# A change to a kernel

A Trainium2 kernel in Tile. Each change is traced through the code before it is run; then its result is given, and at the end why.

## The inputs

From the reference program:

~~~python
D_MODEL = 1024
BATCH = 1
SEQ = 512
DEPTH = 2
GRID_W = 64
EPS = 1e-6
S5_WIDTH = D_MODEL // 2
S5_GROUP = 16
S5_GROUPS = S5_WIDTH // S5_GROUP
S5_STATE = 64
S5_MAX_RE = -1e-4
HEAD_DIM = 64
N_Q_HEADS = (D_MODEL // 2) // HEAD_DIM
N_KV_HEADS = 2
Q_PER_KV = N_Q_HEADS // N_KV_HEADS
ATTN_WIDTH = N_Q_HEADS * HEAD_DIM
KV_WIDTH = N_KV_HEADS * HEAD_DIM
ROPE_AXIS_DIM = HEAD_DIM // 2
ROPE_FREQS = ROPE_AXIS_DIM // 2
ROPE_BASE = 10000.0
Q_BLOCK = 128
HYB_IN = S5_WIDTH + ATTN_WIDTH + 2 * KV_WIDTH
HYB_OUT = S5_WIDTH + ATTN_WIDTH
LRU_WIDTH = D_MODEL
LRU_HEADS = 16
LRU_BLOCK = LRU_WIDTH // LRU_HEADS
CONV_WIDTH = 4
CONV_LEFT = 2
LRU_C = 8.0
D_FF = 4 * D_MODEL
N_EVEN = (DEPTH + 1) // 2
N_ODD = DEPTH // 2
kernel_name = "hybrid_s5_gqa_rglru_encoder"
~~~

The reference program's inputs, by name, type and shape:

~~~text
x: float32 [1, 512, 1024]
c: float32 [1, 1024]
norm_w: float32 [2, 2, 1024]
ada_w: float32 [2, 1024, 6144]
ada_b: float32 [2, 6144]
mlp_w1: float32 [2, 1024, 4096]
mlp_w2: float32 [2, 4096, 1024]
final_norm_w: float32 [1024]
hyb_w_in: float32 [1, 1024, 1280]
s5_lam_re: float32 [1, 2, 32, 64]
s5_lam_im: float32 [1, 2, 32, 64]
s5_log_dt: float32 [1, 2, 32]
s5_b_re: float32 [1, 2, 32, 64, 16]
s5_b_im: float32 [1, 2, 32, 64, 16]
s5_c_re: float32 [1, 2, 32, 16, 64]
s5_c_im: float32 [1, 2, 32, 16, 64]
s5_d: float32 [1, 512]
s5_glu_w: float32 [1, 512, 512]
s5_glu_b: float32 [1, 512]
attn_q_norm: float32 [1, 64]
attn_k_norm: float32 [1, 64]
hyb_w_out: float32 [1, 1024, 1024]
rec_w_in: float32 [1, 1024, 2048]
rec_conv_w: float32 [1, 4, 1024]
rec_conv_b: float32 [1, 1024]
rec_ra_w: float32 [1, 2, 16, 64, 64]
rec_ra_b: float32 [1, 2, 1024]
rec_ix_w: float32 [1, 2, 16, 64, 64]
rec_ix_b: float32 [1, 2, 1024]
rec_lam: float32 [1, 2, 1024]
rec_w_out: float32 [1, 1024, 1024]
~~~

## The kernel

This version passes the check below. Parts that the changes do not touch are left out, as marked.

~~~python
import math
from contextlib import ExitStack
import numpy as np
import concourse.bacc as _bacc
import concourse.bass as bass
import concourse.tile as tile
from concourse import bass_utils, mybir
from concourse._compat import with_exitstack
F32 = mybir.dt.float32
F32R = mybir.dt.float32r
I32 = mybir.dt.int32
AF = mybir.ActivationFunctionType
ALU = mybir.AluOpType
AX = mybir.AxisListType
PSUM = bass.MemoryType.PSUM
P = 128
D = 1024
UNITS = 5
STEPS = ((2, 2),) * 5 + ((2, 1),) + ((0, 0),) * 2
SUMMED = (4, 5)
PREP_V = (2,)
EARLY, FIN = (0, 0, 2), (3, 4)
HK_HYB = ((12, 6), (16, 7))
HK_MLP = ((11, 6), (11, 6))
HK_RG = ((10, 5), (12, 6))
HK_OUT = ((7, 5), (1, 1))
MAGIC = 12582912.0
EPS = 1e-6
_COLS = {}
def _layout():
    off = 0
    for name, n in (
        ("c", 8), ("nw", 32), ("ab", 96), ("fnw", 8), ("glub", 4), ("cw", 32), ("cb", 8),
        ("rab", 16), ("ixb", 16), ("lam", 16), ("s5d", 16), ("lr", 32), ("li", 32), ("ldt", 32),
        ("qn", 64), ("kn", 64), ("qns", 64), ("kns", 64),
    ):
        _COLS[name] = (off, n)
        off += n
    return off
NCOL = _layout()
_CONST = {"ident": (0, 128), "cos": (128, 256), "sin": (384, 256), "dmask": (640, 64), "tmask": (704, 4), "kidx": (708, 64)}
NCONST = 772
LINE = 128
ROUNDED = ("hyb", "att", "s5", "out", "mlp")
XP = 640
class Kern:
    def __init__(self, ctx, tc):
        self.ctx = ctx
        self.tc = tc
        self.nc = tc.nc
        self.uid = 0
        self.pt = {}
        self.rounded = []
        self.hold = self.sel = None
        self.hooks = []
    def pool(self, ctx, name, bufs=1, **kw):
        pool = ctx.enter_context(self.tc.tile_pool(name=name, bufs=bufs, reuse_waits="tile", **kw))
        if name in ROUNDED:
            self.rounded.append(pool)
        return pool
    def nm(self, s):
        self.uid += 1
        return f"{s}_{self.uid}"
    def tl(self, pool, tag, shape, dt=F32, bufs=None):
        kw = {} if bufs is None else {"bufs": bufs}
        n = math.prod(shape[1:])
        full = -(-n // LINE) * LINE
        if full == n or not any(pool is q for q in self.rounded):
            return pool.tile(shape, dt, tag=tag, name=self.nm(tag), **kw)
        t = pool.tile([shape[0], full], dt, tag=tag, name=self.nm(tag), **kw)[:, 0:n]
        return t if len(shape) == 2 else t.rearrange("p (a b) -> p a b", b=shape[2])
    def weights(self, ctx, raw, split, cols=1024, **kw):
        self.hi_eng = self.lo_eng = None
        self.wp = self.pool(ctx, "wp", **kw)
        self.WR, self.WH, self.WC = raw, split, cols
    def banks(self, ctx, **tags):
        pool = self.pool(ctx, "pp", space=PSUM)
        for tag, n in tags.items():
            self.pt[tag] = (pool, n)
    def psum(self, tag="ps"):
        pool, n = self.pt[tag]
        return self.tl(pool, tag, [P, 512], bufs=n)
    def bank(self):
        tag = self.rot[self.ri % len(self.rot)]
        self.ri += 1
        return self.psum(tag)
    def rotate(self, tags):
        self.rot, self.ri = tags, 0
    def setup(self, cols, consts):
        nc, ctx = self.nc, self.ctx
        G, V = nc.gpsimd, nc.vector
# ... lines 92 to 95 left out
        self.hp = self.pool(ctx, "hp")
# ... lines 97 to 100 left out
        ct = self.cp.tile([P, NCOL], F32, tag="cols", name="cols_sb")
        nc.sync.dma_start(ct, cols)
        kt = self.cp.tile([P, NCONST], F32, tag="consts", name="consts_sb")
# ... lines 104 to 108 left out
        self.ones = self.cp.tile([P, 1], F32, tag="ones", name="ones")
        nc.vector.memset(self.ones, 1.0)
        self.quarter = self.cp.tile([P, 1], F32, tag="quarter", name="quarter")
        nc.vector.memset(self.quarter, math.pi / 2)
        self.sel = self.cp.tile([P, 32], F32, tag="sel", name="sel")
        self.glubh = self.cp.tile([P, 4], F32, tag="glubh", name="glubh")
        nc.vector.tensor_scalar(self.glubh, self.col["glub"], 0.5, None, op0=ALU.mult)
    def s5_params(self, sp, tp):
        nc = self.nc
        V = D = nc.vector
        W = 32
        lrin, li, ldt = self.col["lr"], self.col["li"], self.col["ldt"]
        def t(tag, w=W, dt=F32):
            return self.tl(tp, "sm_" + tag, [P, w], dt)
# ... lines 123 to 150 left out
        def reduce(a, n):
            D.tensor_scalar(n, a, 0.15915494309189535, MAGIC, op0=ALU.mult, op1=ALU.add)
            D.tensor_scalar(n, n, MAGIC, None, op0=ALU.subtract)
            for c in (c1, c2, c3):
                D.scalar_tensor_tensor(a, n, -c, a, op0=ALU.mult, op1=ALU.add)
            D.tensor_scalar(a, a, -pi, pi, op0=ALU.max, op1=ALU.min)
        def sincos(co, si, a, n):
            reduce(a, n)
            nc.vector.scalar_tensor_tensor(n, a, -1.0, a, op0=ALU.mult, op1=ALU.min)
            D.tensor_scalar(n, n, math.pi / 2, None, op0=ALU.add)
            nc.scalar.activation(si, a, AF.Sin)
            nc.scalar.activation(co, n, AF.Sin)
# ... lines 163 to 217 left out
            def b4(x):
                return x[:, sl].unsqueeze(2).to_broadcast([P, 16, 4])
# ... lines 220 to 247 left out
    def s5_units(self, sp):
        V = self.nc.gpsimd
        self.s5c, self.s5cd, self.s5u = [], [], {}
        for i in range(UNITS):
            pair = [sp.tile([P, 4, 2, 5, 16], F32, tag=f"s5c{i}{j}", name=f"s5c{i}{j}") for j in range(2)]
            for t in pair:
                V.memset(t.rearrange("p x g s c -> p (x g s c)"), 0.0)
            self.s5c.append(pair)
        self.s5dc = [sp.tile([P, 4, 64], F32, tag=f"s5dc{i}", name=f"s5dc{i}") for i in range(3)]
    def s5_direct(self, sp):
        for i in range(2):
            t = sp.tile([P, 4, 2, 64], F32, tag=f"s5cd{i}", name=f"s5cd{i}")
            self.nc.gpsimd.memset(t.rearrange("p x g n -> p (x g n)"), 0.0)
            self.s5cd.append(t)
    def s5_prep(self, tp, pg, d, bc_dram, eng):
        nc, s5 = self.nc, self.s5
        A = nc.scalar
# ... lines 265 to 269 left out
        def cprod(outr, outi, n, first, second, third, fourth):
            for out, (a1, b1), (a2, b2) in ((outr, first, second), (outi, third, fourth)):
                tmp = self.tl(tp, "s5ptmp", [P, 4, 5, 16], bufs=2)[:, :, 0:n]
                eng.tensor_tensor(out, a1[:, xs].unsqueeze(3).to_broadcast([P, 4, n, 16]),
                                  b1.unsqueeze(2).to_broadcast([P, 4, n, 16]), op=ALU.mult)
                eng.tensor_tensor(tmp, a2[:, xs].unsqueeze(3).to_broadcast([P, 4, n, 16]),
                                  b2.unsqueeze(2).to_broadcast([P, 4, n, 16]), op=ALU.mult)
                eng.tensor_tensor(out, out, tmp, op=ALU.add)
# ... lines 278 to 302 left out
    def s5_phase(self, sp, pg, d, eng):
        er = self.tl(sp, "s5er", [P, 4, 128], bufs=2)
        ei = self.tl(sp, "s5ei", [P, 4, 128], bufs=2)
        c, s = (t[:, d, pg % 2 * 4:pg % 2 * 4 + 4] for t in self.tabs)
        A = self.nc.scalar
        A.copy(er[:, :, 63:127], c)
        A.copy(ei[:, :, 63:127], s)
        A.copy(er[:, :, 0:63], c[:, :, 63:0:-1])
        A.mul(ei[:, :, 0:63], s[:, :, 63:0:-1], -1.0)
        ni = self.tl(sp, "s5ni", [P, 4, 128], bufs=2)
        A.mul(ni[:, :, 0:127], ei[:, :, 0:127], -1.0)
        return er, ei, ni
    def s5_lag(self, tp, pg, mats, d):
        nc = self.nc
        V = nc.vector
# ... lines 318 to 340 left out
    def s5_states(self, sp, pg, d, er, ei, ut):
        nc = self.nc
        V = nc.vector
# ... lines 344 to 372 left out
    def s5_turn(self, pg, d, er, ei, ni, vr, vi, eng, py):
# ... lines 374 to 381 left out
        V = self.nc.vector
# ... lines 383 to 410 left out
    def s5_ut(self, sp, sz):
        nc = self.nc
        ps = self.psum("p5")
        for x in range(4):
            nc.tensor.transpose(ps[:, x * 128:(x + 1) * 128], sz[:, x * 2:x * 2 + 2].rearrange("p g t c -> p (g t c)"), self.ident)
        ut = self.tl(sp, "s5ut", [P, 4, 128], bufs=2)
        nc.scalar.copy(ut.rearrange("p x j -> p (x j)"), ps)
        return ut
    def split(self, hi, lo, src, eng=None, lo_eng=None):
        nc = self.nc
        if eng is nc.gpsimd:
            nc.gpsimd.tensor_scalar(hi, src, 1.0, 0.0, op0=ALU.mult, op1=ALU.add)
        else:
            nc.scalar.copy(hi, src)
        (lo_eng or nc.vector).tensor_tensor(lo, src, hi.bitcast(F32), op=ALU.subtract)
    def wraw(self):
        return self.tl(self.wp, "wr", [P, self.WC], bufs=self.WR)
    def wtile(self, src, pool=None):
        nk, ncol = src.shape[0] // P, src.shape[1]
        n = nk * ncol
        raw = self.wraw()[:, 0:n]
        hi, lo = (self.tl(pool or self.wp, t, [P, self.WC], F32R, bufs=1 if pool else self.WH)[:, 0:n] for t in ("wh", "wl"))
        v = lambda t: t.rearrange("p (a n) -> p a n", a=nk)
        with self.tc.issue_after(self.hold.ins) if self.hold else ExitStack():
            self.wdma = self.nc.sync.dma_start(v(raw), src.rearrange("(a p) n -> p a n", p=P))
        self.split(hi, lo, raw, self.hi_eng, self.lo_eng)
        return v(hi), v(lo)
    def mm3(self, out, wh, wl, xh, xl, first, last):
        mm = self.nc.tensor.matmul
        mm(out, wh, xh, start=first, stop=False)
        mm(out, wh, xl, start=False, stop=False)
        mm(out, wl, xh, start=False, stop=last)
    def manual(self):
        return self.tc.manual_schedule(engines={mybir.EngineType.PE})
    def tick(self):
        if self.hooks:
            self.hooks[0][0] -= 1
            if self.hooks[0][0] <= 0:
                self.hooks.pop(0)[1]()
    def flush(self):
        while self.hooks:
            self.hooks.pop(0)[1]()
    def chunk(self, outs, hi, lo, act, c, kk, tok, first, last, lead=lambda o: True, a0=0):
        mm = self.nc.tensor.matmul
        for o, out in enumerate(outs):
            sl = slice(o * P, (o + 1) * P)
            for a in range(a0, a0 + kk):
                xh, xl = (t[:, tok] for t in act[c * kk + a])
                wh, wl = hi[:, a, sl], lo[:, a, sl]
                mm(out, wh, xh, start=first and a == a0 and lead(o), stop=False, skip_group_check=True)
                mm(out, wh, xl, start=False, stop=False, skip_group_check=True)
                mm(out, wl, xh, start=False, stop=last and a == a0 + kk - 1, skip_group_check=True)
                self.tick()
    def lin_steps(self, ps, w, act, col0, order=None):
        nt = len(ps)
        kk = 8 // nt
        chunks = list(range(len(act) // kk)) if order is None else order
        for i, c in enumerate(chunks):
            hi, lo = self.wtile(w[c * kk * P:(c + 1) * kk * P, col0:col0 + nt * P])
            self.chunk(ps, hi, lo, act, c, kk, slice(0, 512), i == 0, i == len(chunks) - 1)
            yield
    def lin(self, w, act, col0, nt=4, order=None):
        ps = [self.bank() for _ in range(nt)]
        for _ in self.lin_steps(ps, w, act, col0, order):
            pass
        return ps
    def lin_half(self, w, act, col0, nt, order=None, fresh=False):
# ... lines 478 to 480 left out
        for hf in range(2):
# ... lines 482 to 485 left out
            for i, c in enumerate(chunks):
                if hf == 0:
                    ws.append(self.wtile(w[c * kk * P:(c + 1) * kk * P, col0:col0 + nt * P]))
                self.chunk(outs, *ws[i], act, c, kk, slice(hf * 256, hf * 256 + 256), i == 0, i == len(chunks) - 1,
                           lambda o: o % 2 == 0)
            yield outs
    def mm3_tok(self, out, xh, xl, wh, wl, first, last):
        mm = self.nc.tensor.matmul
        mm(out, xh, wh, start=first, stop=False, skip_group_check=True)
        mm(out, xh, wl, start=False, stop=False, skip_group_check=True)
        mm(out, xl, wh, start=False, stop=last, skip_group_check=True)
    def s5_in(self, win, u, half, sz):
        ps = [self.psum(("p5", "ps")[half]) for _ in range(2)]
# ... lines 499 to 510 left out
    def cact(self):
        nc = self.nc
        c = self.col["c"]
        th = self.tl(self.cp, "cth", [P, 8])
        nc.scalar.activation(th, c, AF.Tanh, scale=0.5)
        ca = self.cp.tile([P, 8], F32, tag="cact", name="cact")
        nc.vector.scalar_tensor_tensor(ca, th, 1.0, c, op0=ALU.add, op1=ALU.mult)
        nc.vector.tensor_scalar(ca, ca, 0.5, None, op0=ALU.mult)
        self.ca = ca
        self.mod = {}
    def ada(self, pool, aw, l, q, tag):
        nc = self.nc
        acc = self.tl(pool, "acc", [P, 1024], bufs=1)
        for k in range(8):
            raw = self.wraw()
            nc.sync.dma_start(raw, aw[l, k * 128:(k + 1) * 128, q * 1024:(q + 1) * 1024])
            if k == 0:
                nc.vector.tensor_scalar(acc, raw, self.ca[:, 0:1], None, op0=ALU.mult)
            else:
                nc.vector.scalar_tensor_tensor(acc, raw, self.ca[:, k:k + 1], acc, op0=ALU.mult, op1=ALU.add)
        part = self.tl(pool, "accs", [P, 32], bufs=2)
        for i in range(2):
# ... lines 533 to 535 left out
        ps = self.psum(tag)
        for i in range(4):
            nc.tensor.matmul(ps[i * 32:i * 32 + 32, 0:8], self.sel, part[:, i::4], start=True, stop=True)
        m = self.cp.tile([P, 8], F32, tag=f"mod{l}{q}", name=f"mod{l}{q}")
        o = l * 48 + q * 8
        nc.vector.tensor_tensor(m, ps[:, 0:8], self.col["ab"][:, o:o + 8], op=ALU.add)
        if q in (1, 4):
            o = l * 16 + (q // 3) * 8
            nc.vector.scalar_tensor_tensor(m, m, 1.0, self.col["nw"][:, o:o + 8], op0=ALU.add, op1=ALU.mult)
        self.mod[(l, q)] = m
    def ada_half(self, aw, l, q, half, tag, eng=None, acc=None, raws=None, trn=None):
        nc = self.nc
        acc = self.tl(self.sp, "nacc", [P, 512]) if acc is None else acc()
        c0 = q * 1024 + half * 512
        for k in range(8):
            raw = raws()
            self.adma = nc.scalar.dma_start(raw, aw[l, k * 128:(k + 1) * 128, c0:c0 + 512])
            if k == 0:
                (eng or nc.vector).tensor_scalar(acc, raw, self.ca[:, 0:1], None, op0=ALU.mult)
            elif eng:
                eng.tensor_scalar(raw, raw, self.ca[:, k:k + 1], None, op0=ALU.mult)
                eng.tensor_tensor(acc, acc, raw, op=ALU.add)
            else:
                nc.vector.scalar_tensor_tensor(acc, raw, self.ca[:, k:k + 1], acc, op0=ALU.mult, op1=ALU.add)
        def finish():
            ps = self.psum(tag)
            if trn:
                tr = raws()
                nc.vector.transpose(tr, acc)
                part = trn()
                nc.vector.reduce_sum(part, tr.rearrange("p (a i) -> p a i", i=32), axis=AX.X)
                for i in range(4):
                    nc.tensor.matmul(ps[i * 32:i * 32 + 32, 0:4], self.sel, part[:, i::4], start=True, stop=True)
            else:
                for k in range(4):
                    nc.tensor.matmul(ps[:, k:k + 1], acc[:, k * 128:(k + 1) * 128], self.ones, start=True, stop=True)
            if half == 0:
                self.mod[(l, q)] = self.cp.tile([P, 8], F32, tag=f"mod{l}{q}", name=f"mod{l}{q}")
            m = self.mod[(l, q)][:, half * 4:half * 4 + 4]
            o = l * 48 + q * 8 + half * 4
            nc.vector.tensor_tensor(m, ps[:, 0:4], self.col["ab"][:, o:o + 4], op=ALU.add)
            if q in (1, 4):
                o = l * 16 + (q // 3) * 8 + half * 4
                nc.vector.scalar_tensor_tensor(m, m, 1.0, self.col["nw"][:, o:o + 4], op0=ALU.add, op1=ALU.mult)
        return finish
    def ada_load(self, aw, cb):
        raws = []
        for k in range(8):
            raw = self.tl(self.ap, "actb" if k % 2 else "acta", [P, 2, 256], bufs=8)
            c0 = cb * 256
            self.nc.sync.dma_start(raw, aw[0, k * P:(k + 1) * P, 0:2048].rearrange("p (q n) -> p q n", q=2)[:, :, c0:c0 + 256])
            raws.append(raw)
        return raws
    def ada_block(self, pool, raws, cb, ps, direct=()):
        nc = self.nc
        acc = self.tl(pool, "pexp", [P, 512], bufs=3)
        flat = [raw.rearrange("p q n -> p (q n)") for raw in raws]
        for k in range(8):
            if k in direct:
                for i in range(4):
                    nc.tensor.matmul(ps[:, i:i + 1], flat[k][:, i * P:(i + 1) * P], self.ca[:, k:k + 1],
                                     start=k == direct[0] and i == 0, stop=False, skip_group_check=True)
            elif k == 0:
                nc.vector.tensor_scalar(acc, flat[k], self.ca[:, 0:1], None, op0=ALU.mult)
            else:
                nc.vector.scalar_tensor_tensor(acc, flat[k], self.ca[:, k:k + 1], acc, op0=ALU.mult, op1=ALU.add)
        for i in range(4):
            nc.tensor.matmul(ps[:, i:i + 1], acc[:, i * P:(i + 1) * P], self.ones, start=not direct and i == 0, stop=True, skip_group_check=True)
        m = self.tl(self.cp, f"modb{cb}", [P, 4])
        ab = self.col["ab"].rearrange("p (q n) -> p q n", n=8)[:, 0:2, cb * 2:cb * 2 + 2]
        nc.vector.tensor_tensor(m.rearrange("p (q n) -> p q n", q=2), ps[:, 0:4].rearrange("p (q n) -> p q n", q=2), ab, op=ALU.add)
        nc.vector.scalar_tensor_tensor(m[:, 2:4], m[:, 2:4], 1.0, self.col["nw"][:, cb * 2:cb * 2 + 2], op0=ALU.add, op1=ALU.mult)
        return m
    def rsqrt(self, pool, src, n, div, tag):
        nc = self.nc
        V = nc.vector
        x = self.tl(pool, tag + "x", [P, n])
        y = self.tl(pool, tag + "y", [P, n])
        a = self.tl(pool, tag + "a", [P, n])
        V.tensor_scalar(x, src, 1.0 / div, EPS, op0=ALU.mult, op1=ALU.add)
        nc.scalar.activation(y, x, AF.Sqrt)
        V.reciprocal(y, y)
        V.tensor_tensor(a, y, y, op=ALU.mult)
        V.scalar_tensor_tensor(a, a, -0.5, x, op0=ALU.mult, op1=ALU.mult)
        V.scalar_tensor_tensor(y, a, 1.5, y, op0=ALU.add, op1=ALU.mult)
        return y
    def rstd_bc(self, h, tag):
        nc = self.nc
        acc = self.tl(self.sp, "nacc", [P, 512])
        for k in range(8):
            if k == 0:
                nc.scalar.activation(acc, h[k], AF.Square)
                continue
            sq = self.tl(self.sp, "nt", [P, 512], bufs=2)
# ... lines 630 to 639 left out
    def norm_tile(self, h, bc, s, sh):
        nc = self.nc
        t = self.tl(self.sp, "nt", [P, 512], bufs=2)
        nc.vector.scalar_tensor_tensor(t, h, s, bc, op0=ALU.mult, op1=ALU.mult)
        hi = self.tl(self.ap, "acta", [P, 512], F32R, bufs=8)
        lo = self.tl(self.ap, "actb", [P, 512], F32R, bufs=8)
        nc.scalar.activation(hi, t, AF.Identity, bias=sh)
        self.last = nc.vector.scalar_tensor_tensor(lo, t, sh, hi.bitcast(F32), op0=ALU.add, op1=ALU.subtract)
        return hi, lo
    def square_add(self, h, k, halves):
        nc = self.nc
        if k == 0:
            self.acc = self.tl(self.sp, "nacc", [P, 512])
        for hf in halves:
            sl = slice(hf * 256, hf * 256 + 256)
            if k == 0:
                nc.scalar.activation(self.acc[:, sl], h[:, sl], AF.Square)
                continue
            sq = self.tl(self.sp, "sq", [P, 256], bufs=2)
            nc.scalar.activation(sq, h[:, sl], AF.Square)
            nc.vector.tensor_tensor(self.acc[:, sl], self.acc[:, sl], sq, op=ALU.add)
    def square_part(self, h, hf):
        sq = self.tl(self.sp, "sq", [P, 256], bufs=2)
        self.nc.scalar.activation(sq, h[:, hf * 256:hf * 256 + 256], AF.Square)
        return sq
    def rstd_half(self, bc, hf, sqs):
        nc = self.nc
        o = bc[:, hf * 256:hf * 256 + 256]
        src = [self.acc[:, hf * 256:hf * 256 + 256]] + sqs
        for t in range(2):
            for i, x in enumerate(src):
                nc.tensor.matmul(o[:, t:t + 1], x[:, t * P:t * P + P], self.ones, start=i == 0, stop=i == len(src) - 1)
        return self.rsqrt(self.sp, o[:, 0:2], 2, float(D), f"nr{hf}")
    def rstd_spread(self, bc, hf, y):
        o = bc[:, hf * 256:hf * 256 + 256]
        for t in range(2):
            self.nc.tensor.matmul(o[:, t * P:(t + 1) * P], y[:, t:t + 1].to_broadcast([P, P]), self.ident, start=True, stop=True)
        return o
    def boundary(self, groups, w, act, h, upd, s=None, sh=None, out=None, order=None, side=(), pools=None, tags=("acta", "actb"),
                 wts=None, pre=(), pn=("pn", "pn"), hk=((11, 6), (11, 6))):
        nc = self.nc
# ... lines 681 to 694 left out
        def finish(hf, rs):
            sl = slice(hf * 256, hf * 256 + 256)
            ov = out.rearrange("(a p) n -> p a n", p=P)
            pr = [self.tl(self.ap, "acta", [P, 2, 256], bufs=8) for _ in range(4)]
            for j in range(4):
                for a in range(2):
                    k = 2 * j + a
                    nc.vector.scalar_tensor_tensor(pr[j][:, a], h[k][:, sl], self.col["fnw"][:, k:k + 1], rs, op0=ALU.mult, op1=ALU.mult)
                nc.sync.dma_start(ov[:, 2 * j:2 * j + 2, sl], pr[j])
        def norm(hf, rs):
            sl = slice(hf * 256, hf * 256 + 256)
            for k in range(8):
                if hf == 0:
                    u[k] = tuple(self.tl(q, tag, [P, 512], F32R, bufs=8) for q, tag in zip(pools or (self.ap, self.ap), tags))
                hi, lo = (z[:, sl] for z in u[k])
                if k % 2 == 0:
                    tt = self.tl(self.sp, "nt", [P, 512], bufs=2)
                t = tt[:, k % 2 * 256:k % 2 * 256 + 256]
                nc.vector.scalar_tensor_tensor(t, h[k][:, sl], s[:, k:k + 1], rs, op0=ALU.mult, op1=ALU.mult)
                nc.scalar.activation(hi, t, AF.Identity, bias=sh[:, k:k + 1])
                nc.vector.scalar_tensor_tensor(lo, t, sh[:, k:k + 1], hi.bitcast(F32), op0=ALU.add, op1=ALU.subtract)
        def stats(hf, sqs):
            bc = self.psum(pn[hf])
            y = self.rstd_half(bc, hf, sqs)
            def spread():
                (norm if out is None else finish)(hf, self.rstd_spread(bc, hf, y))
            self.hooks.insert(0, [hk[hf][1], spread])
        with self.manual():
            for hf, outs in enumerate(self.lin_half(w, act, c0 * P, nt, order)):
                self.flush()
                sqs = []
                for o in range(nt):
# ... lines 727 to 729 left out
                    else:
                        sqs.append(self.square_part(h[c0 + o], hf))
                self.hooks.append([hk[hf][0], lambda hf=hf, sqs=sqs: stats(hf, sqs)])
            if out is not None:
                self.flush()
        return u
    def rope_tables(self, hp):
        nc = self.nc
        self.rope = {}
        for nmx, w, ws in (("q", "qn", "qns"), ("k", "kn", "kns")):
            wc = hp.tile([P, 4, 64], F32, tag=f"rc{nmx}", name=f"rc{nmx}")
            wsn = hp.tile([P, 4, 64], F32, tag=f"rs{nmx}", name=f"rs{nmx}")
            for o, tab, wt in ((wc, "cos", w), (wsn, "sin", ws)):
                nc.gpsimd.tensor_tensor(o, self.col[tab].rearrange("p (t d) -> p t d", t=4),
                                        self.col[wt].unsqueeze(1).to_broadcast([P, 4, 64]), op=ALU.mult)
            self.rope[nmx] = (wc, wsn)
    def rope_apply(self, hp, ps, nh, t, which, out, eng):
        V = self.nc.vector
        wc, ws = self.rope[which]
        src = ps.rearrange("p (h a d) -> p h a d", h=nh, a=2)
        m = self.tl(hp, "tmp", [P, 512], bufs=3)[:, 0:nh * 64].rearrange("p (h a d) -> p h a d", h=nh, a=2)
        o = out.rearrange("p h (a d) -> p h a d", a=2)
        bt = lambda z: z[:, t].rearrange("p (a d) -> p a d", a=2).unsqueeze(1).to_broadcast([P, nh, 2, 32])
        V.tensor_tensor(o, src, bt(wc), op=ALU.mult)
        V.tensor_tensor(m, src[:, :, ::-1], bt(ws), op=ALU.mult)
        eng.tensor_tensor(o, o, m, op=ALU.add)
    def head_ss(self, hp, ps, nh, dst):
        sq = self.tl(hp, "tmp", [P, 512], bufs=3)[:, 0:nh * 64]
        self.nc.scalar.activation(sq, ps, AF.Square)
        self.nc.vector.reduce_sum(dst, sq.rearrange("p (h d) -> p h d", h=nh), axis=AX.X)
    def attn_kv(self, hp, psk):
        nc = self.nc
        V = nc.vector
# ... lines 763 to 767 left out
        self.vp = hp.tile([P, 4, 2, 64], F32, tag="vp", name="vp")
# ... lines 769 to 775 left out
        for v in range(2):
# ... lines 777 to 781 left out
            hi = hp.tile([P, 512], F32R, tag=f"kth{v}", name=f"kth{v}")
            lo = hp.tile([P, 512], F32R, tag=f"ktl{v}", name=f"ktl{v}")
            nc.scalar.copy(hi, ps)
            V.tensor_tensor(lo, ps, hi.bitcast(F32), op=ALU.subtract)
            self.kt.append((hi, lo))
    def attn_q(self, hp, psq):
        nc = self.nc
        ss = self.tl(hp, "qss", [P, 4, 8])
        self.qr = []
        for t in range(4):
            self.head_ss(hp, psq[t], 8, ss[:, t])
            o = hp.tile([P, 8, 2, 64], F32, tag=f"qr{t}", name=f"qr{t}")
            self.rope_apply(hp, psq[t], 8, t, "q", o[:, :, 0], nc.gpsimd)
            self.qr.append(o)
            nc.scalar.copy(o[:, :, 1].bitcast(F32R), o[:, :, 0])
            nc.gpsimd.tensor_tensor(o[:, :, 0], o[:, :, 0], o[:, :, 1], op=ALU.subtract)
        self.rq = self.rsqrt(hp, ss.rearrange("p t h -> p (t h)"), 32, 64.0, "rq")
        nc.vector.tensor_scalar(self.rq, self.rq, 0.125, None, op0=ALU.mult)
        self.esum = self.tl(hp, "esum", [P, 8, 4])
    def attn_q2(self, qp, h):
        nc = self.nc
        ps = self.psum("pt")
        for t in range(4):
            nc.tensor.transpose(ps[:, t * 128:(t + 1) * 128], self.qr[t][:, h].rearrange("p u d -> p (u d)"), self.ident)
        q2 = self.tl(qp, "q2", [P, 512], F32R, bufs=2)
        nc.scalar.copy(q2, ps)
        return q2
    def attn_s(self, qp, h, t, q2):
        nc = self.nc
        T = nc.tensor
        kh, kl = self.kt[h // 4]
        sl = slice(t * 128, (t + 1) * 128)
        s = self.psum(f"pa{t % 2}")
        T.matmul(s, q2[:, sl], kh, start=True, stop=False)
        T.matmul(s, q2[:, sl], kl, start=False, stop=True)
        nb = self.tl(qp, "nb", [P, 1], bufs=4)
        nc.vector.reduce_max(nb, s, axis=AX.X, negate=True)
        p = self.tl(qp, "pexp", [P, 512], bufs=3)
        r = self.rq[:, t * 8 + h:t * 8 + h + 1]
        nc.scalar.activation(nb, nb, AF.Identity, scale=r)
        self.exp = nc.scalar.activation(p, s, AF.Exp, bias=nb, scale=r, accum_out=self.esum[:, h, t:t + 1])
        return p
    def attn_t(self, p):
        nc = self.nc
        pt = self.psum("pt")
        for kb in range(4):
            nc.tensor.transpose(pt[:, kb * 128:(kb + 1) * 128], p[:, kb * 128:(kb + 1) * 128], self.ident)
        pts = self.tl(self.qp, "pts", [P, 512], bufs=2)
        nc.scalar.copy(pts, pt)
        return pts
    def attn_v(self, h, t, pts, po):
        h2, v = h % 2, h // 4
        for kb in range(4):
            self.nc.tensor.matmul(po[h2 * 64:h2 * 64 + 64, t * 128:(t + 1) * 128], self.vp[:, kb, v], pts[:, kb * 128:(kb + 1) * 128],
                                  start=(kb == 0), stop=(kb == 3))
    def attention(self, hp, qp, yatt):
        AH = 2
        self.qp = qp
        steps = [(h, t) for h in range(8) for t in range(4)]
        q2 = {0: self.attn_q2(qp, 0)}
        ps = {}
        po = pend = None
        for i in range(32 + AH + 1):
            if i < 32:
                h, t = steps[i]
                if t == 1 and h < 7:
                    q2[h + 1] = self.attn_q2(qp, h + 1)
                ps[i] = self.attn_s(qp, h, t, q2[h])
            self.drain = i >= 32
            yield "S"
            if pend is not None:
                yatt.append(self.attn_finish(hp, pend, po))
                pend = None
                yield "F"
            j = i - AH
            if 0 <= j < 32:
                h, t = steps[j]
                if h % 2 == 0 and t == 0:
                    po = self.psum("po")
                pts = self.attn_t(ps.pop(j))
                yield "T"
                self.attn_v(h, t, pts, po)
                if h % 2 == 1 and t == 3:
                    pend = h // 2
            yield "E"
    def step(self, att):
        for m in att:
            if m == "E":
                return
    def attn_finish(self, hp, pr, po):
# ... lines 872 to 881 left out
        nc.vector.tensor_tensor(y, po, y, op=ALU.mult)
        hi = self.tl(self.ap, "acta", [P, 512], F32R, bufs=8)
        lo = self.tl(self.ap, "acta", [P, 512], F32R, bufs=8)
        self.split(hi, lo, y)
        return hi, lo
    def gelu2(self, g):
        nc = self.nc
        t = self.tl(self.sp, "nt", [P, 512], bufs=2)
        nc.scalar.activation(t, g, AF.Square)
        nc.vector.scalar_tensor_tensor(t, t, 1.0 / 0.044715, g, op0=ALU.add, op1=ALU.mult)
        nc.scalar.activation(t, t, AF.Tanh, scale=0.044715 * math.sqrt(2.0 / math.pi))
        nc.vector.scalar_tensor_tensor(g, t, 1.0, g, op0=ALU.add, op1=ALU.mult)
    def fill(self, op, gts, yatt, acts, gluw, wout, outs):
        nc = self.nc
        def piece(ps, w, a, act, first=False, last=False):
            for o, out in enumerate(ps):
                self.chunk([out], w[0][:, :, o * P:(o + 1) * P], w[1][:, :, o * P:(o + 1) * P], [act], -a, 1, slice(0, 512), first, last, a0=a)
        ins = []
        for g in gts:
            hi = self.tl(self.ap, "actb", [P, 512], F32R, bufs=8)
            lo = self.tl(self.ap, "actb", [P, 512], F32R, bufs=8)
            self.split(hi, lo, g, nc.gpsimd)
            ins.append((hi, lo))
        pa = [self.psum("p5") for _ in range(2)]
        wa = self.wtile(wout[512:1024, 0:256], op)
# ... lines 907 to 910 left out
        for i in range(2):
            ps = [self.psum("pb0"), self.psum("py")]
            for a in range(4):
                piece(ps, gw[i], a, ins[a], a == 0, a == 3)
                yield
            for o in range(2):
                g = gts[2 * i + o]
                th = self.tl(op, "gth", [P, 512], bufs=2)
                nc.scalar.activation(th, ps[o], AF.Tanh, bias=self.glubh[:, 2 * i + o:2 * i + o + 1], scale=0.25)
                nc.vector.scalar_tensor_tensor(g, th, 1.0, g, op0=ALU.add, op1=ALU.mult)
                hi = self.tl(op, "ys5", [P, 512], F32R, bufs=8)
                lo = self.tl(op, "ys5", [P, 512], F32R, bufs=8)
                nc.scalar.mul(hi, g, 0.25)
                nc.vector.scalar_tensor_tensor(lo, g, 0.25, hi.bitcast(F32), op0=ALU.mult, op1=ALU.subtract)
                acts.append((hi, lo))
        ws = [self.wtile(wout[0:512, i * 256:i * 256 + 256]) for i in range(2)]
        pb = [self.psum("pb0"), self.psum("py")]
        for a in (0, 2):
            for i, ps in enumerate((pa, pb)):
                for j in range(2):
                    piece(ps, ws[i], a + j, acts[a + j], i == 1 and a + j == 0)
                    yield
        wb = self.wtile(wout[512:1024, 256:512])
        piece(pa, wa, 2, yatt[2])
        yield
        for a in range(3):
            piece(pb, wb, a, yatt[a])
            yield
        for ps, w in ((pa, wa), (pb, wb)):
            piece(ps, w, 3, yatt[3], last=True)
            yield
        outs += [pa, pb]
    def hybrid(self, rctx, bctx, xT, aw, win, bc, gluw, wout):
        nc = self.nc
        mm = nc.tensor.matmul
        ctx, pctx, wctx, pbctx, sctx = (ExitStack() for _ in range(5))
        hp = self.pool(ctx, "hyb")
        tp = self.pool(pctx, "prep", side="right")
        qp = self.pool(ctx, "att")
        sp = self.pool(sctx, "s5")
        self.bp = sp
        self.s5_units(sp)
        self.weights(wctx, 3, 3, 768)
        self.banks(bctx, p5=2)
        self.banks(pbctx, ps=6)
        prep = lambda i: self.s5_lag(tp, i // 2, self.s5_prep(tp, i // 2, i % 2, bc, self.PREP[i]), i % 2)
        x = []
        for k in range(8):
            t = self.tl(self.hp, "h", [P, 512], bufs=9)
            nc.sync.dma_start(t, xT[k * P:(k + 1) * P])
            x.append(t)
        raws = self.ada_load(aw, 0)
        params = self.s5_params(sp, tp)
        next(params)
        u, w, mods = [], [], []
        psm = self.psum("p5")
        xbc = self.rstd_bc(x, ("ps", "p5"))
        psq = [self.psum() for _ in range(4)]
        psk = [self.psum() for _ in range(2)]
        for k in range(8):
            cb, a = k // 2, k % 2
            if a == 0:
                mods.append(self.ada_block(qp, raws, cb, psm[:, cb * 4:cb * 4 + 4], (1, 3, 5, 7) if cb == 0 else ()))
                w += [self.wtile(win[i * P:(i + 1) * P, 512:1280]) for i in (k, k + 1)]
                if cb < 3:
                    raws = self.ada_load(aw, cb + 1)
            m = mods[cb]
            wh, wl = w[k]
            xh, xl = self.norm_tile(x[k], xbc, m[:, 2 + a:3 + a], m[:, a:a + 1])
            u.append((xh, xl))
            for t in range(4):
                sl = slice(t * P, (t + 1) * P)
                self.mm3_tok(psk[t // 2][:, (t % 2) * 256:(t % 2) * 256 + 256], xh[:, sl], xl[:, sl], wh[:, 0, 512:768], wl[:, 0, 512:768],
                             k == 0 and t % 2 == 0, k == 7 and t % 2 == 1)
            for t in range(4):
                sl = slice(t * P, (t + 1) * P)
                self.mm3_tok(psq[t], xh[:, sl], xl[:, sl], wh[:, 0, 0:512], wl[:, 0, 0:512], k == 0, k == 7)
        with self.tc.issue_after(self.last.ins):
            next(params)
            self.rope_tables(self.pool(wctx, "rope"))
            self.s5_tables(sp, 0)
        accs = [self.tl(self.hp, "h", [P, 512], bufs=9) for _ in range(sum(EARLY))]
        sz = [self.tl(self.hp, "h", [P, 8, 4, 16], bufs=9) for _ in range(4)]
        self.s5_in(win, u, 0, sz)
        prep(0)
        prep(1)
        self.attn_kv(hp, psk)
        self.attn_q(hp, psq)
        self.mods0 = mods0 = [(2, 0), (2, 1), (4, 0), (4, 1), (3, 0), (3, 1)]
        nt = lambda: self.tl(self.sp, "nt", [P, 512], bufs=2)
        fins = []
        for half in range(3):
            if half == 2:
                self.s5_in(win, u, 1, sz)
            for _ in range(EARLY[half]):
                fins.append(self.ada_half(aw, 0, *mods0.pop(0), "p5", acc=lambda: accs[len(fins)], raws=nt))
        wctx.close()
        pbctx.close()
        wctx = ExitStack()
        lp = self.pool(wctx, "loop")
        self.lp = lp
        self.s5_direct(lp)
        for tag, n in self.PB:
            self.banks(bctx, **{tag: n})
        yatt, gts, uts, pys = [], [], [], []
        att = self.attention(hp, qp, yatt)
        out = lambda pg: self.s5_out(lp, pg, uts[pg], pys[pg], gts[pg])
        for i in range(8):
            pg, d = i // 2, i % 2
            if i == 0:
                uts.append(self.s5_ut(lp, sz[0]))
            if d == 1 and pg < 3:
                uts.append(self.s5_ut(lp, sz[pg + 1]))
            if d == 0:
                gts.append(self.tl(self.hp, "h", [P, 512], bufs=9))
            e = self.s5_phase(lp, pg, d, self.POST[i][0])
            if i == 3:
                self.s5_tables(sp, 1)
            v = self.s5_states(lp, pg, d, *e[:2], uts[pg])
            if d == 0:
                pys.append(self.psum("py"))
            self.s5_turn(pg, d, *e, *v, self.POST[i][1], pys[pg])
            for _ in range(STEPS[i][0]):
# ... lines 1034 to 1053 left out
        for k in range(8):
            nc.sync.dma_start(self.xs[k], xT[k * P:(k + 1) * P])
        behind = lambda: self.tc.issue_after(self.scan.ins)
        with behind():
            for g in gts:
                self.gelu2(g)
        acts, ps = [], []
        fill = self.fill(op, gts, yatt, acts, gluw, wout, ps)
        with self.tc.manual_schedule(engines={mybir.EngineType.PE}):
            for m in att:
                with behind():
                    for _ in range((m in "FT") + (m == "T" and self.drain)):
                        next(fill)
# ... lines 1067 to 1069 left out
        return op, acts + yatt, ps
    def hybrid_out(self, ap2, op, acts, ps, wout, aw):
        nc = self.nc
        h = []
        for q, half in self.mods0:
            self.ada_half(aw, 0, q, half, "po", None, lambda: self.tl(op, "aacc", [P, 512], bufs=2),
                          lambda: self.tl(op, "araw", [P, 512], bufs=4), lambda: self.tl(op, "accs", [P, 16], bufs=1))()
        def upd(k, sl, ps):
            if k == len(h):
                h.append(self.tl(self.hp, "h", [P, 512], bufs=9))
            nc.vector.scalar_tensor_tensor(h[k][:, sl], ps, self.mod[(0, 2)][:, k:k + 1], self.xs[k][:, sl], op0=ALU.mult, op1=ALU.add)
        u = self.boundary(((0, 2), (2, 2), (4, 4)), wout, acts, h, upd, lambda: self.mod[(0, 4)], lambda: self.mod[(0, 3)],
                          order=(2, 0, 1, 3), pools=(ap2, self.ap), tags=("actc", "actb"), wts=self.mw, pre=ps, pn=("pt", "pn"), hk=HK_HYB)
        return h, u
    def mlp(self, u, h, w1, w2, g2, side=(), **end):
        nc = self.nc
        side = list(side)
        with ExitStack() as ctx:
            mp = self.pool(ctx, "mlp")
            hid = []
            def hidden(o, sl, ps):
                if o == len(hid):
                    hid.append((self.tl(mp, "hid", [P, 512], F32R, bufs=32), self.tl(mp, "hid", [P, 512], F32R, bufs=32)))
                hi, lo = (t[:, sl] for t in hid[o])
                r = self.tl(mp, "mr", [P, 512], bufs=2)[:, sl]
                nc.scalar.activation(r, ps, AF.Relu)
                sq = self.tl(mp, "msq", [P, 512], bufs=2)[:, sl]
                nc.vector.tensor_tensor(sq, r, r, op=ALU.mult)
                self.last_a = nc.scalar.activation(hi, r, AF.Square)
                self.last_v = nc.vector.tensor_tensor(lo, sq, hi.bitcast(F32), op=ALU.subtract)
            def upd(k, sl, ps):
                nc.vector.scalar_tensor_tensor(h[k][:, sl], ps, g2()[:, k:k + 1], h[k][:, sl], op0=ALU.mult, op1=ALU.add)
            full = slice(0, 512)
            for c in range(2):
                del hid[:]
                for g in range(4):
                    if c == 0 and g == 0:
                        self.hold = self.wdma
                        with self.manual():
                            for hf, outs in enumerate(self.lin_half(w1, u, 0, 4, fresh=True)):
                                for o in range(4):
# ... lines 1111 to 1128 left out
    def rglru(self, u, h, win, gw, wout, g1, s, sh):
        nc = self.nc
        V, A, G = nc.vector, nc.scalar, nc.gpsimd
        self.hi_eng = G
        self.rotate(["ps"])
        with ExitStack() as ctx:
            rp = self.pool(ctx, "rg")
            sp4, nsp4, hra, hix = self.rg
            gws = []
            def gate_weights(n):
                for k in range(len(gws), min(n, 8)):
                    raw = self.tl(rp, "gw", [P, 512], bufs=2)
                    nc.sync.dma_start(raw, gw[:, k * 512:(k + 1) * 512])
                    gws.append(raw)
            gate_weights(2)
            perm = lambda t, n=512: t.rearrange("p (j t) -> p t j", t=4)
            tok = lambda t: t.rearrange("p (t j) -> p t j", j=P)
            hfs = [None] * 8
            def fetch(k, ps, hf, xp):
                if xp is None:
                    xp = self.tl(rp, "xp", [P, XP], bufs=4)
                    G.memset(xp[:, 0:2], 0.0)
                    G.memset(xp[:, 514:515], 0.0)
                ts = slice(0, 4) if hf is None else slice(2 * hf, 2 * hf + 2)
                A.copy(perm(xp[:, 2:514])[:, ts], tok(ps))
                return xp
            def conv(k, xp):
                xc = self.tl(rp, "xc", [P, 512], bufs=3) if k % 4 < 3 else self.tl(self.hp, "h", [P, 512], bufs=9)
                cw = self.col["cw"]
                G.tensor_scalar(xc, xp[:, 0:512], cw[:, 4 * k:4 * k + 1], self.col["cb"][:, k:k + 1], op0=ALU.mult, op1=ALU.add)
                for w in range(1, 4):
                    V.scalar_tensor_tensor(xc, xp[:, w:w + 512], cw[:, 4 * k + w:4 * k + w + 1], xc, op0=ALU.mult, op1=ALU.add)
                return xc
            def split2(hi, lo, src, scalar=None):
                if scalar:
                    A.copy(hi, src)
                else:
                    G.tensor_scalar(hi, src, 1.0, 0.0, op0=ALU.mult, op1=ALU.add)
                V.tensor_tensor(lo, src, hi.bitcast(F32), op=ALU.subtract)
            def gate_split(k):
                hi = self.tl(rp, "gwh", [P, 512], F32R, bufs=2)
                lo = self.tl(rp, "gwl", [P, 512], F32R, bufs=2)
                split2(hi, lo, gws[k])
                return hi, lo
            def parts(k, xc):
                xh, xl = (self.tl(rp, t, [P, 512], F32R, bufs=2) for t in ("xh", "xl"))
                split2(xh, xl, xc, k >= 4)
                return xc, xh, xl
            both = lambda t: t.rearrange("p (d n) -> p d n", d=2)
            def gates(k, xc, xh, xl):
# ... lines 1179 to 1197 left out
                return (a, th, ti), (sig, last)
            def behind(ins):
                st = ExitStack()
                for i in ins:
                    st.enter_context(self.tc.issue_after(i.ins))
                return st
# ... lines 1204 to 1216 left out
            def branch(ps, after, gg=()):
                gg = list(gg)
                with behind(after):
                    for o in range(4):
                        if o == len(gg):
                            gg.append(self.tl(rp, "xp", [P, XP], bufs=4)[:, 0:512])
                        last = (A.activation(gg[o], ps[o], AF.Gelu_apprx_tanh),)
                return gg, last
            def merge(g, gg):
                for o in range(4):
                    if o % 2 == 0:
                        hi2, lo2 = (both(self.tl(rp, t, [P, 1024], F32R, bufs=4)) for t in ("a", "ti"))
                    hi, lo = hi2[:, o % 2], lo2[:, o % 2]
                    V.tensor_tensor(tok(gg[o]), tok(gg[o]), perm(hfs[g * 4 + o]), op=ALU.mult)
                    A.copy(hi, gg[o])
                    V.tensor_tensor(lo, gg[o], hi.bitcast(F32), op=ALU.subtract)
                    ys.append((hi, lo))
# ... lines 1234 to 1274 left out
            def upd(k, sl, ps):
                V.scalar_tensor_tensor(h[k][:, sl], ps, g1[:, k:k + 1], h[k][:, sl], op0=ALU.mult, op1=ALU.add)
            return self.boundary(((0, 4), (4, 4)), wout, ys, h, upd, s, sh, hk=HK_RG)
    def rg_coef(self, pool):
        V, A = self.nc.vector, self.nc.scalar
        with self.tc.issue_after(self.last_a.ins), self.tc.issue_after(self.last_v.ins):
            self.rg_decay(pool, V, A)
# ... lines 1282 to 1296 left out
    def log1p(self, pool, e, ab):
        nc = self.nc
        V, A = nc.vector, nc.scalar
# ... lines 1300 to 1310 left out
def tile_kernel(ctx, tc, cols, consts, xT, bc, gw, ada_w, win0, gluw, wout0, w1, w2, win1, wout1, out):
    K = Kern(ctx, tc)
# ... lines 1313 to 1323 left out
    K.mw, (K.wp, K.WR, K.WH) = (K.wp, K.WR, K.WH), hw
# ... lines 1325 to 1351 left out
def _s5_state(a):
    return a.reshape(2, 16, 2, 64).transpose(2, 3, 0, 1).reshape(128, 32)
def _s5_ldt(a):
    return np.broadcast_to(a.reshape(2, 16, 2, 1), (2, 16, 2, 64)).transpose(2, 3, 0, 1).reshape(128, 32)
def _s5_d(d):
    v = np.broadcast_to(d.reshape(4, 2, 2, 2, 1, 16), (4, 2, 2, 2, 4, 16))
    return v.transpose(2, 4, 5, 0, 1, 3).reshape(128, 16)
def _s5_bc(b_re, b_im, c_re, c_im):
    def st(a):
        return a.reshape(2, 4, 4, 2, 64, 16).transpose(0, 1, 3, 4, 2, 5).reshape(2, 4, 128, 4, 16)
    parts = [st(b_re), st(b_im), st(c_re.transpose(0, 1, 3, 2)), st(c_im.transpose(0, 1, 3, 2))]
    return np.ascontiguousarray(np.stack(parts, axis=3).reshape(8, 128, 256))
def _cols_feat(a):
    a = np.asarray(a).reshape(-1, a.shape[-1] // 128, 128)
    return a.transpose(2, 0, 1).reshape(128, -1)
_HALF = np.arange(64).reshape(2, 2, 16).transpose(1, 0, 2).reshape(64)
def _pack_cols(v):
    out = np.zeros((128, NCOL), np.float32)
    for k, a in v.items():
        o, n = _COLS[k]
        out[:, o:o + n] = a
    return out
def _gate_blocks(ra, ix):
    w = np.stack([ra, ix], axis=1).reshape(2, 2, 8, 2, 64, 64)
    out = np.zeros((2, 64, 2, 2, 8, 2, 64), np.float32)
    for i in range(2):
        out[i, :, :, :, :, i] = w[:, :, :, i].transpose(3, 0, 1, 2, 4)
    return out.reshape(128, 4, 8, 128).transpose(0, 2, 1, 3).reshape(128, 4096)
def _prepare(x, c, norm_w, ada_w, ada_b, mlp_w1, mlp_w2, final_norm_w, hyb_w_in, s5_lam_re, s5_lam_im, s5_log_dt,
             s5_b_re, s5_b_im, s5_c_re, s5_c_im, s5_d, s5_glu_w, s5_glu_b, attn_q_norm, attn_k_norm, hyb_w_out,
             rec_w_in, rec_conv_w, rec_conv_b, rec_ra_w, rec_ra_b, rec_ix_w, rec_ix_b, rec_lam, rec_w_out):
    A = np.asarray
# ... lines 1384 to 1403 left out
def _output(out):
    return np.ascontiguousarray(out.reshape(1024, 4, 128).transpose(2, 1, 0)).reshape(1, 512, 1024)
_INS = [("cols", [128, NCOL]), ("consts", [128, NCONST]), ("xT", [1024, 512]), ("bc", [8, 128, 256]), ("gw", [128, 4096]),
        ("ada_w", [2, 1024, 6144]), ("win0", [1024, 1280]), ("gluw", [512, 512]), ("wout0", [1024, 1024]),
        ("w1", [2, 1024, 4096]), ("w2", [2, 4096, 1024]), ("win1", [1024, 2048]), ("wout1", [1024, 1024])]
def kernel(**inputs):
    arrays = _prepare(**inputs)
    nc = _bacc.Bacc("TRN2", target_bir_lowering=False, num_devices=1, dynamic_dma_scratch_size=2048)
    aps = [nc.dram_tensor(n, s, F32, kind="ExternalInput").ap() for n, s in _INS]
    aps.append(nc.dram_tensor("out", [1024, 512], F32, kind="ExternalOutput").ap())
    with tile.TileContext(nc, schedule_with_timeline_sim=True) as tc:
        tile_kernel(tc, *aps)
    if not nc.is_finalized():
        nc.finalize()
    res = bass_utils.run_bass_kernel_spmd(nc, [{n: a for (n, _), a in zip(_INS, arrays)}], core_ids=[0])
    out = np.asarray(res.results[0]["out"])
    return _output(out)
~~~

## The check

Each version is built for the chip and then run in the instruction-level simulator with its race detector on. The run must end, and the outputs must be finite and agree with the reference within bounds. A version can fail by a data race, a semaphore race, a deadlock, NaN or inf, wrong values, a read of memory that it has not written, or a refusal by the build. The simulator fills memory that was never written with NaN and refuses most reads of bytes that still belong to an earlier tile. Tile gives a tile its slot at its first write; tiles of one tag take their slots in the order in which the code first writes them, while other ready work may be reordered; a deadlock over slots is found when the kernel is built.

## Change 1, to the kernel above

~~~diff
--- before.py
+++ after.py
@@ -970,7 +970,8 @@
         for k in range(8):
             cb, a = k // 2, k % 2
             if a == 0:
-                mods.append(self.ada_block(qp, raws, cb, psm[:, cb * 4:cb * 4 + 4], (1, 3, 5, 7) if cb == 0 else ()))
+                with self.tc.issue_after(self.last.ins) if k else ExitStack():
+                    mods.append(self.ada_block(qp, raws, cb, psm[:, cb * 4:cb * 4 + 4], (1, 3, 5, 7) if cb == 0 else ()))
                 w += [self.wtile(win[i * P:(i + 1) * P, 512:1280]) for i in (k, k + 1)]
                 if cb < 3:
                     raws = self.ada_load(aw, cb + 1)
~~~

### Trace

1. The diff has one hunk, in `hybrid`'s loop `for k in range(8)`. The call `self.ada_block(qp, raws, cb, psm[:, cb * 4:cb * 4 + 4], ...)` is now wrapped in `self.tc.issue_after(self.last.ins) if k else ExitStack()`. It runs at k = 0, 2, 4, 6 (cb 0 to 3). Touched: the VectorE order between `ada_block` and `norm_tile`, and through them the slots of tags `acta` and `actb` (`self.ap`, `bufs=8`), plus `pexp`, `modb{cb}` and `psm`. No tile, shape, index or semaphore in the text changes.

2. Is `self.last` defined when read? `norm_tile` assigns `self.last = nc.vector.scalar_tensor_tensor(lo, ...)`. At k=0 the wrapper is a bare `ExitStack()`. At k=2 the value is the `lo` write of norm 1, at k=4 that of norm 3, at k=6 that of norm 5. The name is bound in time.

3. What does the wrapper constrain? It adds an ordering edge from each instruction traced on that instruction's engine, here VectorE. Within `ada_block` those are the `tensor_scalar`, the seven `scalar_tensor_tensor` operations and the operations making `m`. For cb ≥ 1, `direct` is `()`, so every read of `flat[k]` is a VectorE one. Hence no raw of block cb can be read before norm 2cb−1 has issued its `lo`. The PE matmul with `self.ones` gets no edge but depends on `acc`.

4. Does the new order close a loop through slots? `ada_load` takes `"actb" if k % 2 else "acta"` with `bufs=8`: four `acta` and four `actb` per block. `norm_tile` takes one `acta` (hi) and one `actb` (lo), from the same pool. First writes of `acta` in code order:
   - raws of cb 0: allocations 1–4.
   - k=0, `ada_load(aw, 1)`: 5–8. Norms 0 and 1: 9 and 10.
   - k=2, `ada_load(aw, 2)`: 11–14. Norms 2 and 3: 15 and 16.
   - k=4, `ada_load(aw, 3)`: 17–20. Norms 4 and 5: 21 and 22.
   - k=6, no load (`if cb < 3`). Norms 6 and 7: 23 and 24.

5. First trip: allocation 9 (norm 0) needs one release among the first eight. Block 0 reads raws 0 without an edge, so 9 and 10 get slots. Block 1 (k=2) waits for norm 1, which has its slot. No loop here.

6. Middle trip, cb=1: allocations 11–14 use the two remaining raws 0 slots and two raws 1 slots, freed by block 1, already permitted by norm 1. Norms 2 and 3 use the other two raws 1 slots. Block 2 (k=4) waits for norm 3, which can run. Clear.

7. At k=4, `ada_load(aw, 3)` takes allocations 17–20 from the four slots that raws 2 held, freed by block 2. The eight slots of `acta` now hold hi of u0–u3 and four raws 3 tiles. Norm 4's hi is allocation 21 and needs a release. Twelve raws (0, 1, 2) are free and already reused: 20 − 12 = 8, all live.

8. Can one of those eight be freed? A raws 3 tile frees only after block 3 reads it, and block 3 (k=6) now carries the edge to norm 5's `lo`. Norm 5's hi is allocation 22, behind 21. So norm 4 waits for block 3, block 3 for norm 5, and norm 5 for slots that only block 3 frees. `actb` has the same count: four lo tiles and four raws.

9. Could u0–u3 free early instead? `u.append((xh, xl))` keeps them for `self.s5_in(win, u, 0, sz)` and `self.s5_in(win, u, 1, sz)`. The body of `s5_in` is partly left out, but its printed first line takes `ps` banks for half 1. `self.banks(pbctx, ps=6)` gives six, all held by four `psq` and two `psk`, whose accumulations end only at k == 7. Those need u4 to u7. So the last use of u0 lies beyond the blocked norm, and no release comes from there.

10. Why does the earlier order avoid it? Without the edge, block 3's VectorE work depends only on raws 3, `self.ca` and `pexp` slots, and may be scheduled ahead of norm 4, freeing four slots of each tag. The edge forbids precisely that reordering.

11. Remaining places: `pexp` and `psm` see the same readers and writers; an added order introduces no unordered access and no new operand.

12. The loop in steps 7 to 9 is a fixed count, independent of timing: norm 4 never gets its slot. No race or bad value can be reached first. The forecast is a deadlock over `acta`/`actb` slots, found while the schedule is built.

Verdict before the run: it deadlocks (chance of passing: 3 in 100).

### Result

The version deadlocked.

~~~text
DeadlockException: Deadlock detected!
Tile s5par_290_1458 (needed by I-1459, InstDMACopy from kernel.py::268) is waiting for a slot of tag 's5par' of pool 'prep' (bufs=2); all of that tag's slots are held by s5par_176_910, s5par_191_962.
Tile s5dd_304_1504 (needed by I-1505, InstTensorTensor from kernel.py::330) is waiting for a slot of tag 's5dd' of pool 'prep' (bufs=1); all of that tag's slots are held by s5dd_190_956.
Tile wh_128_613 (needed by I-616, InstTensorCopy from kernel.py::424) is waiting for a slot of tag 'wh' of pool 'wp' (bufs=3); all of that tag's slots are held by wh_103_503, wh_106_509, wh_125_607.
Tile wr_170_842 (needed by I-845, InstDMACopy from kernel.py::435) is waiting for a slot of tag 'wr' of pool 'wp' (bufs=3); all of that tag's slots are held by wr_127_612, wr_164_782, wr_167_812.
Tile acta_117_532 (needed by I-534, InstActivation from kernel.py::646) is waiting for a slot of tag 'acta' of pool 'ap' (bufs=8); all of that tag's slots are held by acta_108_514, acta_110_518, acta_112_522, acta_114_526, acta_73_324, acta_76_354, acta_95_428, acta_98_458.
If the tiles on a line above must be live at the same time, raise bufs= for their tag or give some of them another tag.
  line 1415, in kernel: with tile.TileContext(nc, schedule_with_timeline_sim=True) as tc:
~~~

## Trying a fix

Steps 7 and 8: `acta_117_532` is norm 4's `hi`; its holders are block 3's raws 108, 110, 112, 114 and norms 0 to 3's 73, 76, 95, 98. The wrapper at k=6 sets it off. Block 3 needs an edge to a norm already granted slots.

~~~diff
--- before.py
+++ after.py
@@ -971,5 +971,7 @@
             cb, a = k // 2, k % 2
             if a == 0:
-                with self.tc.issue_after(self.last.ins) if k else ExitStack():
+                if 0 < k < 6:
+                    gate = self.last
+                with self.tc.issue_after(gate.ins) if k else ExitStack():
                     mods.append(self.ada_block(qp, raws, cb, psm[:, cb * 4:cb * 4 + 4], (1, 3, 5, 7) if cb == 0 else ()))
                 w += [self.wtile(win[i * P:(i + 1) * P, 512:1280]) for i in (k, k + 1)]
~~~

Blocks 1 and 2 keep their edges to norms 1 and 3; block 3 now follows norm 3, whose tiles are the sixteenth of each tag and already have slots. Block 3 can then read raws 3 and free four slots of each tag for norms 4 to 7. No space is added. The remaining risk is a second loop hidden behind this one, likely small, since the other waiting tags sit downstream of norm 4. Chance of passing: 90 in 100.

The patched version passed the check.

The run confirms that block 3 behind norm 3 closes no loop over the `acta` and `actb` slots and that no second fault was hidden; it shows nothing of a chip, where the patched version was not run. The patch cures the fault. At k=6 `gate` still holds norm 3's `lo`, so block 3 keeps an edge but gives up the order behind norm 5.

## Why change 1 failed

A reader that frees slots may not be put behind an instruction that first needs one of them. The rule that tiles of one tag are first written in code order is stated in the check; the edge comes from `issue_after`. In the passing kernel nothing tied block 3 to norm 5, so its reads could run first and free the slots.

On a chip. The build stops while the instructions are being ordered, so no program exists and nothing reaches a chip.

The trace in hindsight. The forecast of a deadlock was right, and steps 7 and 8 decide it. The patched version bears them out: only the edge's target for block 3 moved, from norm 5 to norm 3, and the build went through with the same `bufs=8`.

Step 10 is false where it says block 3's VectorE work "depends only on raws 3, `self.ca` and `pexp` slots": the two operations making `m` also read `ps`, `ab` and `nw`. The accumulation that frees the raws fits the words, so the finding stands.

Step 9 rests partly on left-out lines of `s5_in`; the message settles its doubt, since four older `acta` tiles were still held.

To carry over. When an ordering edge is added to the readers of tiles that share a tag with the edge's target or with writes that must come before it, count the live tiles at every trip and check that no slot needed before the edge's target is freed only by those readers.
